# A change to a kernel

A Trainium2 kernel in raw Bass. Each change is traced through the code before it is run; then its result is given, and at the end why.

## The inputs

From the reference program:

~~~python
D_MODEL = 1024
BATCH = 1
SEQ = 256
DEPTH = 1
CTX_LEN = 256
GRID_W = 64
N_HEADS = 8
HEAD_DIM = 64
D_ATTN = N_HEADS * 2 * HEAD_DIM
D_HYENA = D_MODEL
SHORT_CONV = 3
FILTER_EMB = 33
FILTER_ORDER = 64
DECAY_TARGET = 1e-2
FAST_DECAY_PCT = 0.3
SLOW_DECAY_PCT = 1.5
D_FF = 2816
ROPE_THETA = 10000.0
Q_BLOCK = 128
N_MOD = 9
N_PROJ = 3 * D_HYENA + 3 * D_ATTN + 2 * D_MODEL
SPLITS = (3 * D_HYENA, 3 * D_HYENA + D_ATTN, 3 * D_HYENA + 2 * D_ATTN, 3 * D_HYENA + 3 * D_ATTN)
EPS = 1e-6
RWKV_HEAD = 64
RWKV_HEADS = 8
RWKV_DIM = RWKV_HEADS * RWKV_HEAD
W_LORA = 64
A_LORA = 64
G_LORA = 128
DECAY_SCALE = math.exp(-0.5)
LNX_EPS = 64e-5
ATT_HEADS = 8
ATT_KV_HEADS = 2
ATT_HEAD = 64
ATT_DIM = ATT_HEADS * ATT_HEAD
KV_DIM = ATT_KV_HEADS * ATT_HEAD
WINDOW = 128
BLOCK = 128
NEG_INF = -1e30
N_EXPERTS = 16
CAPACITY_FACTOR = 2
EXPERT_FF = 1024
NORM_EPS = 1e-6
RWKV_COLS = 3 * RWKV_DIM + G_LORA + 2 * W_LORA + 2 * A_LORA
_drawn_inputs = setup_inputs
def setup_inputs(seed=0):
    out = dict(first_inputs(seed))
    for name, value in second_inputs(seed + 1).items():
        if name != "x":
            out[name + "_2"] = value
    return out
def setup_inputs(seed=0):
    import zlib
    import numpy as np
    out = dict(_drawn_inputs(seed))
    spreads = {}
    factors = {'norm_g': 3.218,
     'hy_conv_b': 47.46,
     'filt_b1': 5.152,
     'filt_b2': 4.894,
     'filt_b3': 3.166,
     'filt_freq': 8.0,
     'lambda_q1': 5.025,
     'lambda_k1': 7.134,
     'subln_g': 92.349,
     'w_up_f_2': 3.54,
     'w_up_b_2': 3.886,
     'k_k_2': 200.0,
     'ln_x_b_2': 7.825,
     'attn_sink_2': 14.864,
     'a_up_f_2': 2.703,
     'a_up_b_2': 2.935,
     'k_a_2': 3.783,
     'ln_x_w_2': 2.955}
    for name, (base, spread) in spreads.items():
        noise = np.random.default_rng([zlib.crc32(name.encode()), seed]).standard_normal(out[name].shape)
        drawn = base * np.exp(spread * noise) if base else spread * noise
        out[name] = jnp.asarray(drawn.astype(out[name].dtype))
    for name, factor in factors.items():
        out[name] = (out[name] * factor).astype(out[name].dtype)
    return out
~~~

## The kernel

This version passes the check below. Parts that the changes do not touch are left out, as marked.

~~~python
import math
import numpy as np
import concourse.bass as bass
from concourse import mybir
from contextlib import ExitStack
P = 128
D = 1024
T = 256
KD = D // P
D_FF = 2816
FT = D_FF // P
N_MOD = 9
HEADS = 8
# ... lines 14 to 37 left out
H = P // 2
# ... lines 39 to 45 left out
US_K, US_R, US_V, US_G = 2, 6, 10, 14
COLS = [("b_ada", 72), ("g", 48), ("cw0", 24), ("cw1", 24), ("cw2", 24), ("cb", 24), ("hyb", 8), ("subg", 1),
        ("fb", 3), ("ffreq", 1), ("lam", 4), ("nmix", 8), ("mup", 15), ("mun", 15), ("w0", 8), ("a0", 8),
        ("kk", 4), ("ka", 4), ("rk", 4), ("lnw", 4), ("lnb", 4), ("nffn", 8), ("nfin", 8), ("sink", 8)]
# ... lines 50 to 63 left out
def _rot(n, banks=(0, 1, 2, 3)):
    return {b: len(range(i, n, len(banks))) for i, b in enumerate(banks)}
# ... lines 66 to 74 left out
for _s in range(2):
    STAGES += [(f"am{_s}", {2: 6, 6: 6}), (f"inv{_s}", {0: 5, 3: 5, 1: 5, 5: 5}),
               (f"wv{_s}", {0: 1, 3: 1, **({7: 1, 5: 1} if _s else {})}), *(() if _s else (("bq1", {5: 1, 6: 1, 0: 1, 3: 1}),)), (f"far{_s}", {1: 1, 2: 1}),
               (f"tail{_s}", {6: 2 - _s, 3: 1, 0: 1, 5: 1, 1: 1 - _s, 7: 2})]
# ... lines 79 to 88 left out
OUT_SUMS = {r: i for i, r in enumerate((1, 3, 5, 7, 9, 11))}
X_SUMS = {r: i for i, r in enumerate((0, 2, 4, 6, 8, 10, 12, 13, 14))}
BEFORE = {r: (list(fam)[i - 1] if i else None) for fam in (OUT_SUMS, X_SUMS) for r, i in fam.items()}
def pair_count(at, a, b=0):
    i, q_ = at
    return a * q_ + b if i is None else i * (4 * a) + (a * (2 + q_) + b)
def set_count(at, a, b=0):
    i, q_ = at
# ... lines 97 to 103 left out
def nth(at, a=1, b=0):
# ... lines 105 to 109 left out
def gate2_at(t):
    return (f"tail{t // 2}", 7, t % 2) if t < 4 else ("gates2", 2 + t % 2, t // 2 - 2)
AQ_BANKS = (7, 5, 6, 0, 1, 2)
BQ_AT = {(0, 0): ((0, 0), (1, 0)), (0, 1): ((3, 0), (7, 0)), (1, 0): ((5, 0), (6, 0)), (1, 1): ((0, 0), (3, 0))}
FILL_BANKS = (2, 6)
U_BANKS = (6, 3)
WV_BANKS = (((0,), (3,)), ((0, 7), (3, 5)))
# ... lines 117 to 172 left out
        for par in range(2):
# ... lines 174 to 204 left out
def out_slabs(w):
    b = blocks(w)
    out = np.zeros((KD // 2, OUT_STEPS, 16, P, P), b.dtype)
    for p in range(KD // 2):
        for c in range(OUT_STEPS):
            ks = list(out_step(c))
            for n, (o, lo) in enumerate(((0, 0), (0, OUT_HALF), (1, 0), (1, OUT_HALF))):
# ... lines 212 to 221 left out
def lay_out(inp):
# ... lines 223 to 268 left out
    parts = {
# ... lines 270 to 277 left out
        "kk": cols(g["k_k_2"][0]), "ka": cols(g["k_a_2"][0]), "rk": cols(g["r_k_2"][0].reshape(-1)),
# ... lines 279 to 296 left out
def build(nc, dram, out_dram):
# ... lines 298 to 301 left out
    mult, add, sub, mx_op, mn_op = ALU.mult, ALU.add, ALU.subtract, ALU.max, ALU.min
    ds = bass.ds
    ctx = ExitStack()
    with ctx:
# ... lines 306 to 312 left out
        def page(at, words, a=None):
# ... lines 314 to 345 left out
        def c(name, j=0, n=1):
            return col_sb[:, COL0[name] + j:COL0[name] + j + n]
# ... lines 348 to 440 left out
        US = page(8, 15 * 256, 256)
# ... lines 442 to 459 left out
        QQ = page(15, 4096, 128)
        KT = page(17, 2048, 128)
        BT = page(18, 2048, 128)
        AM = page(19, 16 * 384, 384)
        AM_KQ, AM_KR, AM_BR = 0, P, 2 * P
        XT = page(4, 1024, H)
        EB = page(4.5, 1024, H)
        Vtok = page(5, 1024, 512)
# ... lines 468 to 475 left out
        nU = [page(11.75, 512, 64), page(11.25, 512, 64)]
        toks = page(12, 2048, 512)
        rkk = US[:, US_K:US_K + 4, :]
# ... lines 479 to 508 left out
        state_v = sq[:, 0:512].rearrange("p (d j n) -> p d j n", d=2, n=64)
# ... lines 510 to 514 left out
        ps = [ctx.enter_context(nc.psum_tensor(f"bank{i}", [P, 512], fp32)) for i in range(8)]
# ... lines 516 to 605 left out
        rk_step = sem("rk_step")
# ... lines 607 to 642 left out
        def take(pe, stage, b, k):
            v = FILLS[stage][b] + k
            if not (isinstance(v, int) and v == 0):
                pe.wait_ge(evac[b], v)
# ... lines 647 to 692 left out
        def _(sp):
# ... lines 694 to 759 left out
            for j, used in enumerate((3, 4, 5, 7)):
# ... lines 761 to 768 left out
            for n, (lo, hi) in enumerate(((0, 4), (4, 6), (6, 7), (7, 8))):
# ... lines 770 to 772 left out
            for n, q_ in enumerate((1, 2, 0, 3)):
                if q_:
                    sp.wait_ge(out_ready, q_)
                else:
                    sp.wait_ge(out_pool, 1)
                sp.dma_start(out_dram[:, 512 * q_:512 * q_ + 512], page(6 + q_ / 4, 512)).then_inc(out_stored, 16)
            sp.wait_ge(out_stored, 64)
        @block.gpsimd
        def _(pool):
            nc.gpsimd.memset(cond_s[:, :], 0.0).then_inc(zeros_set, 1)
            nc.gpsimd.memset(eps[:, 0:1], EPS).then_inc(zeros_set, 1)
            nc.gpsimd.memset(eps[:, 1:2], LNX_EPS).then_inc(zeros_set, 1)
            nc.gpsimd.memset(fh[:, 0:T], 0.0).then_inc(zeros_set, 1)
            def sum_squares(r, n, terms=KD):
                _, _, at = sums(r)
                acc = sum_slot(r, n)
                for j in range(1, terms):
                    pool.wait_ge(xsum_ready, KD * at + j + 1)
                    if j > 1:
                        pool.wait_ge(xsum_used, 7 * at + j)
                    ins = nc.gpsimd.tensor_tensor(acc, square_slot(r, 0, n) if j == 1 else acc, square_slot(r, j, n), add)
                    if j < KD - 1:
                        ins.then_inc(xsum_used, 2 if j == 1 else 1)
                    else:
                        ins.then_inc(xacc_ready, 1)
            sum_squares(0, 512)
            w = ring[0]
            pool.wait_ge(slab_loaded[0], 16)
            nc.gpsimd.tensor_tensor(in_s1[0], w[:, 8:12, :], w[:, 12:16, :], add).then_inc(ws_ready, 1)
            pool.wait_ge(ws_ready, 1)
            nc.gpsimd.tensor_tensor(in_s2[0], in_s1[0], w[:, 0:4, :], sub).then_inc(ws_ready, 1)
            nc.gpsimd.tensor_tensor(w[:, 8:12, :], w[:, 0:4, :], w[:, 8:12, :], sub).then_inc(ws_ready, 1)
            pool.wait_ge(ws_ready, 2)
            nc.gpsimd.tensor_tensor(in_s4[0], w[:, 4:8, :], in_s2[0], sub).then_inc(ws_ready, 1)
            sum_squares(2, T)
            sum_squares(4, T)
            pool.wait_ge(h_ready, 3 * KD)
            nc.gpsimd.tensor_tensor(kv_t1, kv_t3, h1[:, 0:4, 0:T], sub).then_inc(ht_ready, 1)
            nc.gpsimd.tensor_tensor(kv_t3, h1[:, 4:8, T:2 * T], kv_t3, sub).then_inc(ht_ready, 1)
            pool.wait_ge(ht_ready, 7)
            nc.gpsimd.tensor_tensor(kv_t2, h1[:, 4:8, T:2 * T], kv_t1, sub).then_inc(ht_ready, 1)
            pool.wait_ge(ht_ready, 9)
            nc.gpsimd.tensor_tensor(kv_t4, h1[:, 4:8, 0:T], kv_t2, sub).then_inc(ht_ready, 1)
            for n in range(8):
                slab, s, made = SLAB0["k"] + n, n % 2, 4 * (FT + OUT_SUMMED) + 4 * n
                w0, w1, w2, w3 = kv_blocks(n)
                pool.wait_ge(slab_loaded[slab % RING], 16 * (slab // RING + 1))
                if n > 1:
                    pool.wait_ge(ws_used, FT + OUT_SUMMED + n - 1)
                nc.gpsimd.tensor_tensor(kv_s1[s], w2, w3, add).then_inc(ws_ready, 1)
                pool.wait_ge(ws_ready, made + 1)
                nc.gpsimd.tensor_tensor(kv_s2[s], kv_s1[s], w0, sub).then_inc(ws_ready, 1)
                nc.gpsimd.tensor_tensor(w2, w0, w2, sub).then_inc(ws_ready, 1)
                pool.wait_ge(ws_ready, made + 2)
                nc.gpsimd.tensor_tensor(kv_s4[s], w1, kv_s2[s], sub).then_inc(ws_ready, 1)
            pool.wait_ge(y_ready, 4)
            t1, t2, t3, t4 = (gate_tok[:, 4 * n:4 * n + 4, :] for n in range(4))
            first, second = slice(0, P), slice(P, T)
            nc.gpsimd.tensor_tensor(t1, h1[:, 0:4, second], h1[:, 0:4, first], sub).then_inc(tt_ready, 1)
            nc.gpsimd.tensor_tensor(t3, h1[:, 4:8, second], h1[:, 0:4, second], sub).then_inc(tt_ready, 1)
            pool.wait_ge(tt_ready, 1)
            nc.gpsimd.tensor_tensor(t2, h1[:, 4:8, second], t1, sub).then_inc(tt_ready, 1)
            pool.wait_ge(tt_ready, 3)
            nc.gpsimd.tensor_tensor(t4, h1[:, 4:8, first], t2, sub).then_inc(tt_ready, 1)
            for r in (6, 8, 10, 12):
                sum_squares(r, P)
            kd256 = page(4, 2048, 256)
            pool.wait_ge(mu_ready, 1)
            for n in range(4, 8):
                evacuated(pool, "lora", *lora_at(n))
            for d in range(2):
                for j in range(4):
                    nc.gpsimd.tensor_scalar(kd256[:, 4 * d + j, :], iclr[:, 4 * d + j, :], c("ka", j), tiny[:, 28 + j:29 + j],
                                            mult, add).then_inc(kd_scaled, 1)
            pool.wait_ge(kkr_ready, 1)
            for d in range(2):
                pool.wait_ge(kd_scaled, 4 * d + 4)
                nc.gpsimd.tensor_tensor(kd256[:, 4 * d:4 * d + 4, :], kd256[:, 4 * d:4 * d + 4, :], US[:, US_K:US_K + 4, :], mult)\
                    .then_inc(kd_ready, 1)
            for t in range(US_R, US_R + 4):
                evacuated(pool, "shift", *shift_at(t))
# ... lines 854 to 865 stand in the diff
                                        level[:, N_LEV * d + lv:N_LEV * d + lv + 1, :].to_broadcast([P, 8, H]), mult)\
                    .then_inc(nl_ready, 1)
            pool.wait_ge(keys_ready, 2)
            for s in range(2):
                for d in range(2):
                    if s:
                        got(pool, "inv0", 3 * d, 4)
                    if d == 0:
                        for par in range(2):
                            evacuated(pool, f"bq{s}", *BQ_AT[s, 0][par])
                    else:
                        pool.wait_ge(ad_ready, s + 1)
                    level_part(s, d, 0)
                for lv in range(1, N_LEV):
                    for d in range(2):
                        if lv == 1:
                            pool.wait_ge(x_init, 2 * s + d + 1)
                        else:
                            got(pool, f"inv{s}", 3 * d, lv - 2)
                        level_part(s, d, lv)
# ... lines 886 to 891 stand in the diff
            got(pool, "batt", 7, 0)
            nc.gpsimd.tensor_tensor(gdiag, ident.unsqueeze(1).to_broadcast([P, KD, P]),
                                    c("nffn", 0, 8).unsqueeze(2).to_broadcast([P, KD, P]), mult).then_inc(router_ready, 1)
            sum_squares(13, P, KD - 1)
            sum_squares(14, P, KD - 1)
            evacuated(pool, "moe", 2, 3 * N_GROUPS + 1)
            pool.wait_ge(fin_scaled, 2)
            nc.gpsimd.tensor_tensor(outb[:, 0:2, :], outb[:, 0:2, :], sd[:, 0:T].unsqueeze(1).to_broadcast([P, 2, T]), mult)\
                .then_inc(out_pool, 1)
        @block.tensor
        def _(pe):
            mm = nc.tensor.matmul
            st = Stream(pe, slab_loaded, slab_started, ring, RING)
            def product(out, k_tiles, rhs, last_sem=None, norm=None, arrived=None):
                for k in range(k_tiles):
                    if norm is not None:
                        pe.wait_ge(h_ready, KD * norm + k + 1)
                    if arrived is not None:
                        arrived(k)
                    w, first = st.block()
                    ins = mm(out, lhsT=w, rhs=rhs(k), start=k == 0, stop=k == k_tiles - 1)
                    if first:
                        ins.then_inc(slab_started, 1)
                if last_sem is not None:
                    ins.then_inc(last_sem, 1)
            def stat(r, j, n):
                ready, used, at = sums(r)
                pe.wait_ge(ready, KD * at + j + 1)
                if j == 0:
                    pe.wait_ge(evac[4], norm_fill(r))
                mm(ps[4][:, 0:n], lhsT=ones, rhs=square_slot(r, j, n), start=j == 0, stop=j == 7)\
                    .then_inc(used if j < 7 else full[4], 1)
            def stat_of_sum(r, n):
                pe.wait_ge(oacc_ready if r in OUT_SUMS else xacc_ready, sums(r)[2] + 1)
                if r:
                    pe.wait_ge(evac[4], norm_fill(r))
                mm(ps[4][:, 0:n], lhsT=ones, rhs=sum_slot(r, n), start=True, stop=True).then_inc(full[4], 1)
            def tiles(stage, count, k_tiles, rhs, n=T, norm=None, after=None):
                for t in range(count):
                    b = t % 4
                    take(pe, stage, b, t // 4)
                    product(ps[b][:, 0:n], k_tiles, rhs, full[b], norm if t == 0 else None)
                    if after:
                        after(t)
            def ada_sums(stage, k, kp):
                if kp == 0:
                    take(pe, stage, 7, k)
                pe.wait_ge(head_in[4 * k + kp], 16)
                slab = head_flat[4 * k + kp]
                for q_ in range(4):
                    half, par = q_ // 2, q_ % 2
                    ins = mm(ps[7][32 * q_:32 * q_ + 32, :], lhsT=cond_v[:, 2 * kp + par, :],
                             rhs=slab[:, par * D + half * 512:par * D + half * 512 + 512],
                             start=kp == 0, stop=kp == KD // 2 - 1)
                if kp == KD // 2 - 1:
                    ins.then_inc(full[7], 1)
            def ada_columns(stage, k, k_rows):
                evacuated(pe, stage, 7, k_rows)
                take(pe, stage, 6, k)
                for j in range(4):
                    ins = mm(ps[6][:, 4 * j:4 * j + 4], lhsT=ada_rows[k][:, j * P:j * P + P], rhs=adasel,
                             start=True, stop=True)
                ins.then_inc(full[6], 1)
            def sine_layer(n):
                take(pe, "mlp", 5, n)
                if n == 0:
                    mm(ps[5][0:64, 0:T], lhsT=filt[0:33, 0:64], rhs=zT[0:33, :], start=True, stop=True)\
                        .then_inc(full[5], 1)
                else:
                    pe.wait_ge(sin_ready, n)
                    rows = 64 * n
                    mm(ps[5][0:rows, 0:T], lhsT=filt[:, 64 * n:64 * n + rows], rhs=fh[0:64, 0:T], start=True, stop=True)\
                        .then_inc(full[5], 1)
            def keep_busy(n):
                mm(ps[3][:, 0:n], lhsT=ones, rhs=small[:, 0:n], start=True, stop=True)
            pe.wait_ge(filters_in, 32)
            sine_layer(0)
            pe.wait_ge(consts_in, 16)
            keep_busy(480)
            sine_layer(1)
# ... lines 972 to 1346 left out
            def half_tiles(stage, norm, after):
                held = []
                for half in range(2):
                    for t, b in enumerate(EARLY):
# ... lines 1351 to 1396 left out
            def lora_up(n):
# ... lines 1398 to 1400 left out
                for q_ in range(2):
                    j = 2 * half + q_
                    ins = mm(ps[b][:, q_ * T:q_ * T + T],
                             lhsT=lora[64 * d:64 * d + 64, which * 512 + j * P:which * 512 + j * P + P],
                             rhs=US[64 * d:64 * d + 64, which, :], start=True, stop=True)
# ... lines 1406 to 1431 left out
            for ch in range(2):
                to_tokens(5 + ch, 0, lambda j: US[:, US_V + j, ch * P:ch * P + P])
            def own_products(s):
                for d in range(2):
                    for par in range(2):
                        take(pe, f"bq{s}", *BQ_AT[s, d][par])
                    ch = d if s == 0 else 1 - d
                    for j in range(4):
                        row = 8 * d + 2 * j + ch
                        for par, q_ in ((0, 0), (1, 1), (0, 1), (1, 0)):
                            b, r64, o64 = BQ_AT[s, d][par][0], slice(H * par, H * par + H), slice(H * q_, H * q_ + H)
                            ins = mm(ps[b][o64, H * j:H * j + H], lhsT=BT[r64, row, o64], rhs=QQ[r64, 2 * row, o64],
                                     start=True, stop=True)
                            if d == 0 and j == 3 and q_ != par:
                                ins.then_inc(full[b], 1)
                for j in range(4):
                    for d, par in ((0, 0), (1, 1), (0, 1), (1, 0)):
                        row = 8 * d + 2 * j + (d if s == 0 else 1 - d)
                        b, r64 = BQ_AT[s, 1][par][0], slice(H * par, H * par + H)
                        k64, o64 = (slice(0, H), slice(H, P))[::1 - 2 * d]
                        ins = mm(ps[b][k64, T + H * j:T + H * j + H], lhsT=BT[r64, row, k64], rhs=QQ[r64, 2 * row, o64],
                                 start=True, stop=True)
                        if j == 3 and d != par:
                            ins.then_inc(full[b], 1)
            pe.wait_ge(keys_ready, 1)
            own_products(0)
            bl = [st.block() for _ in range(KD)]
            take(pe, "aq", AQ_BANKS[5], 0)
            for tt in range(2):
                for k in range(KD):
                    ins = mm(ps[AQ_BANKS[5]][:, tt * P:tt * P + P], lhsT=h[:, k, tt * P:tt * P + P], rhs=bl[k][0],
                             start=k == 0, stop=k == KD - 1)
                    if tt == 0 and bl[k][1]:
                        ins.then_inc(slab_started, 1)
            ins.then_inc(full[AQ_BANKS[5]], 1)
            pe.wait_ge(keys_ready, 2)
            keys_to_tokens(0)
            keys_to_tokens(1)
            pe.wait_ge(keys_ready, 3)
            def gate2(t, lo=0, hi=KD):
                stage, b, use = gate2_at(t)
                if lo == 0:
                    take(pe, stage, b, use)
                for k in range(lo, hi):
                    w, first = st.block()
                    ins = mm(ps[b][:, 0:T], lhsT=w, rhs=h[:, k, :], start=k == 0, stop=k == KD - 1)
                    if first:
                        ins.then_inc(slab_started, 1)
                if hi == KD:
                    ins.then_inc(full[b], 1)
            lo64, hi64 = slice(0, H), slice(H, P)
            def pair_products(s, p):
                d = p // 2 if p < 4 else p - 4
                ch = d if s == 0 else 1 - d
                for b in FILL_BANKS:
                    take(pe, f"am{s}", b, p)
                for j in range(2 * (p % 2), 2 * (p % 2) + 2) if p < 4 else range(4):
                    row = 8 * d + 2 * j + ch
                    for par, r64 in enumerate((lo64, hi64)):
                        b = FILL_BANKS[par]
                        if p < 4:
                            o = j % 2 * T
                            ins = mm(ps[b][:, o:o + T], lhsT=KT[r64, row, :], rhs=QQw[r64, row, :], start=True, stop=True)
                            last = j % 2 == 1
                        else:
                            ins = mm(ps[b][:, j * P:j * P + P], lhsT=BT[r64, row, :], rhs=QQ[r64, 2 * row + 1, :], start=True, stop=True)
                            last = j == 3
                        if last:
                            ins.then_inc(full[b], 1)
            def wanted_values(s):
                for b in FILL_BANKS:
                    evacuated(pe, f"am{s}", b, 3)
                if s == 0:
                    for d in range(2):
                        take(pe, "wv0", WV_BANKS[0][d][0], 0)
                    for hd in range(HEADS):
                        for d, near in enumerate((lo64, hi64)):
                            mm(ps[WV_BANKS[0][d][0]][near, 64 * hd:64 * hd + 64], lhsT=AM[near, 8 * d + hd, near],
                               rhs=Vtok[near, d, 64 * hd:64 * hd + 64], start=True, stop=True)
                    for hd in range(HEADS):
                        for d, far in enumerate((hi64, lo64)):
                            b = WV_BANKS[0][d][0]
                            ins = mm(ps[b][far, 64 * hd:64 * hd + 64], lhsT=AM[:, 8 * d + hd, far],
                                     rhs=Vtok[:, d, 64 * hd:64 * hd + 64], start=True, stop=True)
                            if hd == HEADS - 1:
                                ins.then_inc(full[b], 1)
                    return
                evacuated(pe, "tail0", 1, 0)
                evacuated(pe, "tail0", 6, 1)
# ... lines 1521 to 1537 stand in the diff
                    for hd in range(HEADS):
                        for q_ in range(2):
                            r64 = slice(H * q_, H * q_ + H)
                            ins = mm(out[r64, H * hd:H * hd + H], lhsT=lhs[r64, 8 * d + hd, :],
                                     rhs=rhs[r64, 8 * d + hd, :], start=True, stop=True)
                    return ins
                pair_products(s, 0)
                for lv in range(1, N_LEV):
                    for d in range(2):
                        b = 3 * d
                        pe.wait_ge(nl_ready, s * 2 * N_LEV + lv * 2 + d + 1)
                        if lv == 1:
                            pe.wait_ge(x_first, 2 * s + d + 1)
                        else:
                            evacuated(pe, f"inv{s}", (1, 5)[d], lv - 2)
                        take(pe, f"inv{s}", b, lv - 1)
                        diagonal(ps[b], d, NL, Xw).then_inc(full[b], 1)
                    for d in range(2):
                        b, bx = 3 * d, (1, 5)[d]
                        evacuated(pe, f"inv{s}", b, lv - 1)
                        if lv > 1:
                            pe.wait_ge(xt_ready, turned_back(s, lv - 1, d))
                        take(pe, f"inv{s}", bx, lv - 1)
                        diagonal(ps[bx], d, XT, Pw).then_inc(full[bx], 1)
                    pair_products(s, lv)
                wanted_values(s)
                for par in range(2):
                    evacuated(pe, f"bq{s}", *BQ_AT[s, 1][par])
                for d in range(2):
                    evacuated(pe, f"inv{s}", (1, 5)[d], 4)
                take(pe, f"far{s}", 1, 0)
                for hd in range(HEADS):
                    for d in range(2):
                        r64, o64 = (lo64, hi64)[::1 - 2 * d]
                        ins = mm(ps[1][o64, H * hd:H * hd + H], lhsT=FB[s][r64, hd, :],
                                 rhs=Xw[r64, 8 * d + hd, :], start=True, stop=True)
                ins.then_inc(full[1], 1)
                if s == 0:
                    own_products(1)
                else:
                    gate2(2, 0, 4)
                evacuated(pe, f"far{s}", 1, 0)
                for d in range(2):
                    pe.wait_ge(xt_ready, turned_back(s, N_LEV - 1, d))
                take(pe, f"far{s}", 2, 0)
                for hd in range(HEADS):
                    for d in range(2):
                        r64, o64 = (hi64, lo64)[::1 - 2 * d]
                        ins = mm(ps[2][o64, H * hd:H * hd + H], lhsT=PF[r64, hd, :],
                                 rhs=XT[r64, 8 * d + hd, :], start=True, stop=True)
                ins.then_inc(full[2], 1)
                gate2(2 * s, 4 * s, 7)
                for d in range(2):
                    for b in WV_BANKS[s][d]:
                        evacuated(pe, f"wv{s}", b, 0)
                    take(pe, f"tail{s}", U_BANKS[d], 0)
                for hd in range(HEADS):
                    for d, near in enumerate((lo64, hi64)):
                        mm(ps[U_BANKS[d]][near, 64 * hd:64 * hd + 64], lhsT=XT[near, 8 * d + hd, :], rhs=Wsb[d][near, hd, :],
                           start=True, stop=True)
                gate2(2 * s, 7, KD)
                gate2(2 * s + 1, 0, 3)
                evacuated(pe, f"far{s}", 2, 0)
                for hd in range(HEADS):
                    for d, far in enumerate((hi64, lo64)):
                        ins = mm(ps[U_BANKS[d]][far, 64 * hd:64 * hd + 64], lhsT=EB[:, 8 * d + hd, :], rhs=Wsb[d][:, hd, :],
                                 start=True, stop=True)
                        if hd == HEADS - 1:
                            ins.then_inc(full[U_BANKS[d]], 1)
# ... lines 1607 to 1627 stand in the diff
                        take(pe, "tail0", b, d)
                        for j in range(4):
                            heads = [(2 * j + par, ps[b][64 * par:64 * par + 64, 64 * j:64 * j + 64]) for par in range(2)]
                            for hd, o in heads:
                                mm(o, lhsT=toks[:, 2 * d, 64 * hd:64 * hd + 64], rhs=Vtok[:, ch, 64 * hd:64 * hd + 64],
                                   start=True, stop=False)
                            for hd, o in heads:
                                ins = mm(o, lhsT=toks[:, 2 * d + 1, 64 * hd:64 * hd + 64], rhs=nU[d][:, hd, :],
                                         start=False, stop=True)
                        ins.then_inc(full[b], 1)
            def band_scores(n):
                j, par = n // 2, n % 2
                b = n % 2
                take(pe, "batt", b, n // 2)
                for qb in range(2):
                    ins = mm(ps[b][:, qb * T:qb * T + T], lhsT=qa[64 * par:64 * par + 64, j, qb * P:qb * P + P],
                             rhs=ka[64 * par:64 * par + 64, :], start=True, stop=True)
                ins.then_inc(full[b], 1)
            pe.wait_ge(g_ready, 1)
            for i in range(2):
                take(pe, "gn", 2 + i, 0)
                for q_ in range(2):
                    j = 2 * i + q_
                    ins = mm(ps[2 + i][:, q_ * T:q_ * T + T], lhsT=g_up[:, j * P:j * P + P],
                             rhs=US[:, US_G, :], start=True, stop=True)
                ins.then_inc(full[2 + i], 1)
            evacuated(pe, "tail1", 0, 0)
            evacuated(pe, "tail1", 5, 0)
            for i in range(2):
                take(pe, "gn", i, 0)
                mm(ps[i][:, :], lhsT=blk, rhs=page(5.5 + 0.25 * i, 512), start=True, stop=True).then_inc(full[i], 1)
            pe.wait_ge(rk_step, 6)
            for i in range(2):
                take(pe, "gn", 5 + i, 0)
                mm(ps[5 + i][:, :], lhsT=blk, rhs=page(8, 15 * 256)[:, (US_K + 2 * i) * T:(US_K + 2 * i + 2) * T],
                   start=True, stop=True).then_inc(full[5 + i], 1)
            for b in AQ_BANKS:
                evacuated(pe, "aq", b, 0)
            band_scores(0)
            pe.wait_ge(gsq_ready, 1)
            for i in range(2):
                take(pe, "gn", 5 + i, 1)
                mm(ps[5 + i][:, :], lhsT=blk, rhs=gsq[:, i * 512:i * 512 + 512], start=True, stop=True)\
                    .then_inc(full[5 + i], 1)
            for n in range(HEADS):
                j, par = n // 2, n % 2
                if n + 1 < HEADS:
                    band_scores(n + 1)
                gate2(min(2 * n, HEADS - 4 + n) + 4)
                pe.wait_ge(p_ready, HEADS + n + 1)
                b = 5 + n % 2
                take(pe, "batt", b, n // 2)
                for qb in range(2):
                    for kt in range(2):
                        ins = nc.tensor.transpose(ps[b][:, kt * T + qb * P:kt * T + qb * P + P],
                                                  bp[:, 2 * (n % 2) + qb, kt * P:kt * P + P], ident)
                ins.then_inc(full[b], 1)
                if n < HEADS - 4:
                    gate2(2 * n + 5)
                evacuated(pe, "batt", b, n // 2)
                if par == 0:
                    take(pe, "batt", 7, j)
                for kt in range(2):
                    ins = mm(ps[7][64 * par:64 * par + 64, 0:T], lhsT=va[:, kt, 64 * par:64 * par + 64],
                             rhs=bpT[:, 2 * (n % 2) + kt, :], start=kt == 0, stop=kt == 1)
                if par:
                    ins.then_inc(full[7], 1)
            evacuated(pe, "batt", 7, 3)
            tiles("proja", KD, 4, lambda k: oa[:, k, :])
            pe.wait_ge(yr_ready, 1)
            tiles("projr", KD, 4, lambda k: yr[:, k, :])
            def stat_column(r):
                ready, used, at = sums(r)
                pe.wait_ge(used, 7 * at + 7)
                pe.wait_ge(evac[4], norm_fill(r))
                mm(ps[4][:, 0:1], lhsT=sum_slot(r, P), rhs=ones[:, 0:1], start=True, stop=False)
                pe.wait_ge(ready, KD * at + KD)
                mm(ps[4][:, 0:1], lhsT=square_slot(r, KD - 1, P), rhs=ones[:, 0:1], start=False, stop=True)\
                    .then_inc(full[4], 1)
            def route(tt, lo=0, hi=KD):
# ... lines 1708 to 1924 left out
        def _(act):
# ... lines 1926 to 2195 left out
            for t in range(15):
                b, use = shift_at(t)
                got(act, "shift", b, use)
                A(US[:, t, :], ps[b][:, 0:T], ACT.Copy, scale=rt[:, 256 + t:257 + t]).then_inc(us_scaled, 1)
                if t == 6:
                    evacuated(act, "shift", 0, 0)
                    A(US[:, 0, :], US[:, 0, :], ACT.Tanh).then_inc(act_us, 1)
# ... lines 2203 to 2231 left out
            for k in range(3):
# ... lines 2233 to 2237 left out
                for b in (5, 6):
                    got(act, "toks", b, k)
                    dst = Vtok[:, b - 5, :] if k == 0 else toks[:, 2 * (k - 1) + b - 5, :]
                    A(dst, ps[b][:, :], ACT.Copy).then_inc(evac[b], 1)
            evacuated(act, "shift", *shift_at(14))
            A(US[:, US_G, :], US[:, US_G, :], ACT.Sigmoid).then_inc(g_ready, 1)
# ... lines 2244 to 2247 left out
            for s in range(2):
# ... lines 2249 to 2253 left out
                for d in range(2):
                    for par, b in enumerate(WV_BANKS[s][d]):
# ... lines 2256 to 2261 left out
                got(act, f"far{s}", 1, 0)
                A(PF, ps[1][:, :].rearrange("p (i n) -> p i n", n=H), ACT.Copy).then_inc(evac[1], 1)
                for d in range(2):
                    far = (slice(H, P), slice(0, H))[d]
                    act.wait_ge(xt_ready, turned_back(s, N_LEV - 1, d))
                    A(EB[far, 8 * d:8 * d + 8, :], XT[far, 8 * d:8 * d + 8, :], ACT.Copy)
                got(act, f"far{s}", 2, 0)
                for d in range(2):
                    near = (slice(0, H), slice(H, P))[d]
                    ins = A(EB[near, 8 * d:8 * d + 8, :], ps[2][near, :].rearrange("p (i n) -> p i n", n=H), ACT.Copy, scale=-1.0)
# ... lines 2272 to 2275 left out
                got(act, f"tail{s}", U_BANKS[0], 0)
                A(nU[0], ps[U_BANKS[0]][:, :].rearrange("p (h n) -> p h n", n=64), ACT.Copy, scale=-1.0).then_inc(evac[U_BANKS[0]], 1)
# ... lines 2278 to 2385 left out
        def _(dve):
# ... lines 2387 to 2466 left out
            for n in range(3):
                if n == 2:
                    dve.wait_ge(w4_in, 16)
                    for m, op in enumerate((add, sub)):
# ... lines 2471 to 3034 left out
            def shifted(t):
                b, dst = shift_at(t)[0], US[:, t, :]
# ... lines 3037 to 3040 left out
            def kk_scaled():
                for t in range(US_K, US_K + 4):
                    evacuated(dve, "shift", *shift_at(t))
                for j in range(3):
                    do(ts_(kkr[:, j, :], US[:, US_K + j, :], c("kk", j), None, mult))
                ts_(kkr[:, 3, :], US[:, US_K + 3, :], c("kk", 3), None, mult).then_inc(kkr_ready, 1)
# ... lines 3047 to 3053 left out
            def decay_sums(d):
                for n in range(2 * d, 2 * d + 2):
                    evacuated(dve, "lora", *lora_at(n))
                for row in range(8 * d, 8 * d + 8):
                    do(V.tensor_tensor_scan(cum[:, row, :], ones, sig[:, row, :], 0.0, mult, add))
# ... lines 3059 to 3091 left out
            r_rows = page(8, 15 * 256, P)[:, 2 * US_R:2 * US_R + 8, :]
            QQv = QQ.rearrange("p (a w) n -> p a w n", w=2)
# ... lines 3094 to 3099 left out
            for d, o in enumerate(halves):
# ... lines 3101 to 3116 left out
            def first_inverse(s):
                for d in range(2):
                    dve.wait_ge(nl_ready, s * 2 * N_LEV + d + 1)
                    if s:
                        got(dve, "tail0", U_BANKS[d], 0)
# ... lines 3122 to 3126 left out
            def pair_masked(s, p):
# ... lines 3128 to 3130 left out
                for par, b in enumerate(FILL_BANKS):
                    got(dve, f"am{s}", b, p)
                    rows = AM[:, 8 * d:8 * d + 8, :].rearrange("p (j r) n -> p j r n", r=2)
# ... lines 3134 to 3137 left out
                    else:
                        V.copy_predicated(rows[:, :, par, AM_BR:AM_BR + P], keep_bits[:, d, P:2 * P].unsqueeze(1).to_broadcast([P, 4, P]),
                                          ps[b][:, :].rearrange("p (j n) -> p j n", n=P)).then_inc(evac[b], 1)
            dve.wait_ge(masks_in, 48)
            dve.wait_ge(rk_step, 1)
            first_inverse(0)
            for s in range(2):
# ... lines 3145 to 3161 left out
                got(dve, f"tail{s}", U_BANKS[1], 0)
                ts_(nU[1], ps[U_BANKS[1]][:, :].rearrange("p (h n) -> p h n", n=64), -1.0, None, mult).then_inc(evac[U_BANKS[1]], 1)
                if s == 0:
                    first_inverse(1)
                for d in range(2):
                    ch = d if s == 0 else 1 - d
                    w_c = wkv[:, :, ch * P:ch * P + P]
                    y_ps = ps[5 * d][:, :].rearrange("p (j n) -> p j n", n=P)
                    got(dve, f"tail{s}", 5 * d, 0)
                    if s == 0:
                        b = 5 * d + 1
                        V.tensor_copy(w_c, y_ps).then_inc(evac[5 * d], 1)
                        got(dve, "tail0", b, d)
                        tt_(state_v[:, d, :, :], ps[b][:, 0:256].rearrange("p (j n) -> p j n", n=64),
                            scl[:, 4 * d:4 * d + 4].unsqueeze(2).to_broadcast([P, 4, 64]), mult).then_inc(evac[b], 1)
                    else:
                        evacuated(dve, "tail0", 5 - 5 * d, 0)
                        tt_(w_c, w_c, y_ps, add).then_inc(evac[5 * d], 1)
            wkv_flat = page(5.5, 1024)
            evacuated(dve, "tail1", 0, 0)
            evacuated(dve, "tail1", 5, 0)
# ... lines 3183 to 3358 left out
~~~

## The check

Each version is built for the chip and then run in the instruction-level simulator with its race detector on. The run must end, and the outputs must be finite and agree with the reference within bounds. A version can fail by a data race, a semaphore race, a deadlock, NaN or inf, wrong values, a read of memory that it has not written, or a refusal by the build. The simulator fills memory that was never written with NaN and refuses most reads of bytes that still belong to an earlier tile.

## Change 1, to the kernel above

~~~diff
--- before.py
+++ after.py
@@ -854,12 +854,7 @@
             pool.wait_ge(kd_ready, 2)
             nc.gpsimd.tensor_tensor(rkk, kd256[:, 0:4, :], kd256[:, 4:8, :], add).then_inc(rk_step, 1)
             nc.gpsimd.memset(page(19, 2048), 0.0).then_inc(am_zero, 1)
-            pool.wait_ge(rk_step, 1)
-            for j in range(4):
-                nc.gpsimd.tensor_scalar(rkk[:, j, :], rkk[:, j, :], c("rk", j), None, mult).then_inc(rk_step, 1)
             nc.gpsimd.memset(page(20, 2048), 0.0).then_inc(am_zero, 1)
-            pool.wait_ge(rk_step, 5)
-            nc.gpsimd.tensor_tensor(rkk, rkk, US[:, US_R:US_R + 4, :], mult).then_inc(rk_step, 1)
             def level_part(s, d, lv):
                 u8 = slice(8 * d, 8 * d + 8)
                 nc.gpsimd.tensor_tensor(NL[:, u8, :], AD[s][:, u8, :],
@@ -886,6 +881,12 @@
                     if s == 0 and lv == 1:
                         pool.wait_ge(keys_ready, 3)
                         nc.gpsimd.memset(page(21, 2048), 0.0).then_inc(am_zero, 1)
+                if s == 0:
+                    pool.wait_ge(rk_step, 1)
+                    for j in range(4):
+                        nc.gpsimd.tensor_scalar(rkk[:, j, :], rkk[:, j, :], c("rk", j), None, mult).then_inc(rk_step, 1)
+                    pool.wait_ge(rk_step, 5)
+                    nc.gpsimd.tensor_tensor(rkk, rkk, US[:, US_R:US_R + 4, :], mult).then_inc(rk_step, 1)
             pool.wait_ge(router_in, 16)
             nc.gpsimd.tensor_tensor(router_v, router_v, c("nffn", 0, 8).unsqueeze(2).to_broadcast([P, KD, N_EXP]), mult)\
                 .then_inc(router_ready, 1)
@@ -1521,17 +1522,21 @@
                 for d in range(2):
                     for b in WV_BANKS[1][d]:
                         take(pe, "wv1", b, 0)
+                for j in range(4):
+                    for par in range(2):
+                        for d in range(2):
+                            for o64 in (lo64, hi64):
+                                hd = 2 * j + par
+                                mm(ps[WV_BANKS[1][d][par]][o64, 64 * j:64 * j + 64], lhsT=AM[:, 8 * d + hd, o64],
+                                   rhs=Vtok[:, 1 - d, 64 * hd:64 * hd + 64], start=j == 0, stop=False)
+                for d in range(2):
                     for j in range(4):
-                        for par in range(2):
-                            hd = 2 * j + par
-                            mm(ps[WV_BANKS[1][d][par]][:, 64 * j:64 * j + 64], lhsT=AM[:, 8 * d + hd, AM_KQ:AM_KQ + P],
-                               rhs=Vtok[:, 1 - d, 64 * hd:64 * hd + 64], start=True, stop=False)
                         row = 8 * d + 2 * j + 1 - d
-                        for par, r64 in enumerate((lo64, hi64)):
-                            b = WV_BANKS[1][d][par]
-                            ins = mm(ps[b][:, 64 * j:64 * j + 64], lhsT=QQ[r64, 2 * row, :], rhs=state_v[r64, d, j, :],
-                                     start=False, stop=True)
-                            if j == 3:
+                        for par, q_ in ((0, 0), (1, 1), (0, 1), (1, 0)):
+                            b, r64, o64 = WV_BANKS[1][d][par], (lo64, hi64)[par], (lo64, hi64)[q_]
+                            ins = mm(ps[b][o64, 64 * j:64 * j + 64], lhsT=QQ[r64, 2 * row, o64], rhs=state_v[r64, d, j, :],
+                                     start=False, stop=j == 3)
+                            if j == 3 and q_ != par:
                                 ins.then_inc(full[b], 1)
             for s in range(2):
                 def diagonal(out, d, lhs, rhs):
@@ -1607,21 +1612,25 @@
                 gate2(2 * s + 1, 3)
                 for b in FILL_BANKS:
                     evacuated(pe, f"am{s}", b, 5)
+                if s:
+                    for d in range(2):
+                        take(pe, "tail1", 5 * d, 0)
+                        for j in range(4):
+                            for par, r64 in enumerate((lo64, hi64)):
+                                mm(ps[5 * d][r64, j * P:j * P + P], lhsT=state_v[r64, d, j, :],
+                                   rhs=QQ[r64, 2 * (8 * d + 2 * j + 1 - d) + 1, :], start=j == 0, stop=False)
                 for d in range(2):
                     ch = d if s == 0 else 1 - d
+                    if s == 0:
+                        take(pe, "tail0", 5 * d, 0)
+                    for hd in range(HEADS):
+                        o = ps[5 * d][64 * (hd % 2):64 * (hd % 2) + 64, hd // 2 * P:hd // 2 * P + P]
+                        mm(o, lhsT=Vtok[:, ch, 64 * hd:64 * hd + 64], rhs=AM[:, 8 * d + hd, AM_KR:AM_KR + P],
+                           start=s == 0 and hd < 2, stop=False)
                     evacuated(pe, f"tail{s}", U_BANKS[d], 0)
-                    take(pe, f"tail{s}", 5 * d, 0)
-                    for j in range(4):
-                        row = 8 * d + 2 * j + ch
-                        heads = [(2 * j + par, ps[5 * d][64 * par:64 * par + 64, j * P:j * P + P]) for par in range(2)]
-                        for hd, o in heads:
-                            mm(o, lhsT=Vtok[:, ch, 64 * hd:64 * hd + 64], rhs=AM[:, 8 * d + hd, AM_KR:AM_KR + P],
-                               start=True, stop=False)
-                        for hd, o in heads:
-                            ins = mm(o, lhsT=nU[d][:, hd, :], rhs=AM[:, 8 * d + hd, AM_BR:AM_BR + P], start=False, stop=s == 0)
-                        if s:
-                            for r64, (hd, o) in zip((lo64, hi64), heads):
-                                ins = mm(o, lhsT=state_v[r64, d, j, :], rhs=QQ[r64, 2 * row + 1, :], start=False, stop=True)
+                    for hd in range(HEADS):
+                        o = ps[5 * d][64 * (hd % 2):64 * (hd % 2) + 64, hd // 2 * P:hd // 2 * P + P]
+                        ins = mm(o, lhsT=nU[d][:, hd, :], rhs=AM[:, 8 * d + hd, AM_BR:AM_BR + P], start=False, stop=hd >= HEADS - 2)
                     ins.then_inc(full[5 * d], 1)
                     if s == 0:
                         b = 5 * d + 1
~~~

### Trace

1. The diff, hunk by hunk.
 - Pool, setup: the `rk_step` wait for 1, four `tensor_scalar` on `rkk[:, j, :]`, the wait for 5 and the multiply by US rows 6 to 9 leave the place between the memsets of pages 19 and 20.
 - Pool, level loop: the same block returns under `if s == 0`, after the level loops of s = 0.
 - PE, `wanted_values(1)`: AM/Vtok products, banks 0, 7, 3, 5, split into 64-column halves, `start=j == 0`; QQ/state products split by output half, `stop=j == 3`, increment at `j == 3 and q_ != par`.
 - PE, tail: for s = 1 state products move first with both `take`s; KR products precede the wait for nU; BR products come last; start and stop flags change; banks 0 and 5.

2. `rk_step` counts. The add gives 1, four scalars give 2 to 5, the multiply gives 6. Every increment is on Pool, and the order is unchanged. `pool.wait_ge(rk_step, 1)` and `pool.wait_ge(rk_step, 5)` travel with the block, so the in-place reads keep their semaphore orders. The block sits outside the level loops and runs for s = 0 only, so the total stays 6.

3. Who waits on it? The vector engine has `dve.wait_ge(rk_step, 1)` before `first_inverse(0)`, met by the add that did not move. PE has `pe.wait_ge(rk_step, 6)` before reading rows `US_K + 2 * i`, after both s passes. Could Pool fail to reach the block without PE passing that wait? Pool needs the `bq0` evacuations, `ad_ready` 1, `x_init`, `inv0` fills and `keys_ready` 3 first. The `inv0` fills come from work PE issues long before the rk wait, the `bq0` evacuations and `ad_ready` from `act`, `x_init` and `keys_ready` from the vector engine. No cycle appears.

4. `am_zero` order: pages 19 and 20 are cleared in sequence, then page 21 at s = 0, lv = 1. The counts remain 1, 2, 3 in that order. The page 20 clear only becomes earlier. Does that touch live data? AM begins at page 19 with 16*384 = 6144 words, thus pages 19 to 21 in units of 2048; the removed `rk_step` waits concern only US rows, and any prior tenant of page 20 would have been guarded before the first memset, since no wait about that page stood between. Closed by the content of the removed waits.

5. The moved rk block reads US rows 6 to 9 and rewrites rows 2 to 5 later. Are those bytes reused in between? Page 8 plus 512 to 2560 words is the range. Page 4 (XT, EB), page 5 (Vtok), 11.25 and 11.75 (nU), 12 (toks), and 15 to 21 lie outside it. The printed vector line for `r_rows` is a view used with `QQv`. `act` writes row 14 with Sigmoid and row 0 with Tanh, outside the range. PE's `to_tokens` reads rows 10 to 13. The placements of AD, NL, Xw and Pw are left out, so no fault can be taken from them. The rows 2 to 5 were live until PE's gn read in either version.

6. wv1 start bits. For d = 0, par = 0 the bank is 0. Trip j = 0: output lo64 with `start` true clears quadrants 0 and 1 of the whole 2 KiB bank, and hi64 clears quadrants 2 and 3. The Trainium skill's PSUM page gives that zero region as bank by written quadrants. Trip j = 1 with start false writes columns 64 to 127, whose bits are clear, so it overwrites. Trip j = 3 writes 192 to 255 alike. (d, par) map to banks 0, 7, 3, 5, all distinct, so no other start falls between. Stale data is not added.

7. wv1 second part. For d = 0, j = 0, row = 1; par = 0 uses QQ rows 0 to 63 with output halves lo and hi into bank 0, both with bits set by step 6, so they accumulate. Covered combinations are (0,0), (1,1), (0,1), (1,0): each bank gets both halves. At j = 3 the increments fall on (0,1) for the first bank and (1,0) for the second, each the last write of its bank. One increment per bank matches `{0: 1, 3: 1, 7: 1, 5: 1}`. The operand `QQ[r64, 2 * row, o64]` is 64 by 64, rhs 64 by 64, base partitions equal. Row tile par writes only bank par, so different row tiles never share a bank within this part. The K=128 products ahead occupy all rows and overlap with either.

8. wv1 operands: `AM[:, 8 * d + hd, o64]` equals columns 0 to 63 and 64 to 127, the old KQ range since AM_KQ = 0. `evacuated(pe, "am1", b, 3)` covers KQ, and `evacuated(pe, "tail0", 1, 0)` plus `(6, 1)` cover `state_v`, which the vector engine writes with the increment on banks 1 and 6.

9. Tail, s = 0. d = 0: take bank 0; hd = 0 starts partitions 0 to 63, columns 0 to 127; hd = 1 starts 64 to 127. hd = 2, with start false, lands on columns 128 to 255 with clear bits and overwrites; hd = 7 likewise at 384 to 511. Then BR adds onto set bits; hd = 6 and 7 carry stop, and `ins` is hd = 7, the last write. TensorE MATMULs complete in program order, so `full[0]` is raised after all of them. d = 1 repeats this in bank 5.

10. Tail, s = 1. State products, d = 0, j = 0: lo64 rows write partitions 0 to 63, hi64 rows write 64 to 127, so the two row tiles stay in different quadrants of bank 0. Start is at j = 0 only; j = 1 to 3 overwrite clear bits across columns 128 to 511. KR with `start=s == 0 and hd < 2` is false, and every one of the 512 columns has its bit set in both halves, so it accumulates. BR does too. The sum is the same three terms as before. QQ index: 2 * (8d + 2j + 1 - d) + 1 equals the old `2 * row + 1` with ch = 1 - d.

11. Can the earlier takes hang? For s = 1, bank 0 and 5 need the wv1 drains, which PE already awaited through `evacuated(pe, f"wv{s}", b, 0)` before the U products. For s = 0 the old code also took the bank before any KR or BR, only after the nU wait; both U fills were already signalled by PE, so the evacuating engines owe nothing to the swapped order.

12. Reads before write: KR and BR need AM, closed by `evacuated(pe, f"am{s}", b, 5)`, which stands before the state products. nU[d] is read first by BR, and `evacuated(pe, f"tail{s}", U_BANKS[d], 0)` still precedes it. Vtok was already read by wanted values. No nU read escapes its wait.

13. Weighing. No fault is met on the printed lines. The riskiest new access is the KR product with start false over state products or clear bits; it is closed by `start=j == 0` per 64-partition half and by one bank per (d, par) or per d. The remaining doubt is reuse of US rows 6 to 9 by left-out buffers before the late multiply. A pass is expected.

Verdict before the run: it passes the check (chance of passing: 79 in 100).

### Result

The version passed the check. It also gave the right result on a Trainium2 chip.

## Why change 1 passed

A near version failed with a data race:

~~~text
PsumBankConflict: PSUM bank conflict (core 0): PE WRITE(bank7) and the earlier PE WRITE(bank7) both use PSUM bank 7, partitions 0-31, and nothing orders them: the earlier instruction is PE instruction #4834 and engine PE is only synchronized with PE instructions through #4811. PSUM collision: two Tensor Engine matmuls from different row tiles (stationary operands at SBUF partitions 0 and 64, tiling mode 64x64) write the same PSUM bank quadrant (partitions 0-63 and 0-63) without ordering. The PE array runs different row tiles of one tiling mode concurrently; on trn2 this is NRT error 1004 (PSUM_COLLISION) at 4 or more fp32 columns per matmul and silently wrong sums at 1-2 columns.
[cut]
~~~

From that version to this one:

~~~diff
--- before.py
+++ after.py
@@ -1525,14 +1525,9 @@
                 for j in range(4):
                     for par in range(2):
-                        for d, near in enumerate((lo64, hi64)):
-                            hd = 2 * j + par
-                            mm(ps[WV_BANKS[1][d][par]][near, 64 * j:64 * j + 64], lhsT=AM[near, 8 * d + hd, near],
-                               rhs=Vtok[near, 1 - d, 64 * hd:64 * hd + 64], start=j == 0, stop=False)
-                for j in range(4):
-                    for par in range(2):
-                        for d, far in enumerate((hi64, lo64)):
-                            hd = 2 * j + par
-                            mm(ps[WV_BANKS[1][d][par]][far, 64 * j:64 * j + 64], lhsT=AM[:, 8 * d + hd, far],
-                               rhs=Vtok[:, 1 - d, 64 * hd:64 * hd + 64], start=j == 0, stop=False)
+                        for d in range(2):
+                            for o64 in (lo64, hi64):
+                                hd = 2 * j + par
+                                mm(ps[WV_BANKS[1][d][par]][o64, 64 * j:64 * j + 64], lhsT=AM[:, 8 * d + hd, o64],
+                                   rhs=Vtok[:, 1 - d, 64 * hd:64 * hd + 64], start=j == 0, stop=False)
                 for d in range(2):
                     for j in range(4):
~~~

The change could most easily break where `wanted_values(1)` puts two kinds of product into one bank. The later QQ products contract 64 rows: `lhsT=QQ[r64, 2 * row, o64]`, with par = 1 standing at partitions 64 to 127 and writing both output halves of bank 7.

In the near version, `lhsT=AM[near, 8 * d + hd, near]` for d = 0, par = 1 put a 64-row stationary operand at partition 0 into partitions 0 to 63 of the same bank 7. The message names row tiles 0 and 64 in mode 64x64, so the pair is likely that product and the QQ product (par 1, q_ 0). The K = 128 far products issued between them did not order the pair for the checker.

The passing version has `lhsT=AM[:, 8 * d + hd, o64]`, contracting all 128 rows, so no AM product of `wanted_values(1)` is a 64x64 row tile. The QQ products give each bank one row tile, since `WV_BANKS[1][d][par]` follows par.

The rule is that different row tiles of one tiling mode must not write one bank and quadrant unordered. It comes from the message, and the Trainium skill's PSUM page agrees. In the tail, lo64 and hi64 state products share bank 0 or 5 but write separate quadrants. The start flags hold too: one start per half, with later columns overwriting on clear bits.

The trace in hindsight. The forecast was right. Step 7 decided the row-tile question: "Row tile par writes only bank par", and the AM products are K=128. It did not ask what a 64-row AM product would do there, and the last step named the KR accumulation as the riskiest access instead. Recounted: `rk_step` 6, one `full` per wv1 bank, wv1 start bits, tail columns to 511. Step 1 is false in one detail: the wait for 5 and the multiply stood after the memset of page 20, and only the wait for 1 and the four scalars stood between the two memsets. Nothing later rests on it. Step 3's origin of the `bq0` evacuations, `ad_ready`, `x_init` and `keys_ready`, and step 5's reuse of US rows, rested on left-out lines. The pass settles both for the simulator: the late multiply neither deadlocked nor met overwritten rows.

To carry over. When a full-row matmul is split into smaller ones that accumulate with other partial-row matmuls in one PSUM bank, list each product's stationary start partition and output quadrants, and check that no bank and quadrant receives two row tiles of one tiling mode without ordering.
